# Decoder block: three attention kinds, cross attention, convolutional gated feed-forward

A Trainium2 kernel in Tile, and a series of changes to it. Each change is traced through the code, then its result is given.

Weights stream as `Piece` objects through a ring of four `raw` tiles loaded on the SP queue; ACT copies each half piece into a float32r `hi` tile and DVE subtracts to form `lo`, four halves ahead of PE. The main loop makes one step per half piece: new `hi` copies, the functions registered by `before`, the matching `lo` subtractions, the step's matmuls, then the functions registered by `after`. Through self-attention, projection sums use five `acc` banks of PSUM, while scores, transposes and head outputs share three `at` banks. Group A's projections fill steps 0 to 35, group C's 36 to 71 and group B's 72 to 95, so `startA` is 36, `startC` 72 and `startB` 88, and each self-attention head's stages are placed at steps counted from these. Tile adds the semaphores, and a tile that needs a slot waits until an earlier tile of its tag has had its last read.

## The inputs

The reference program's inputs, by name, type and shape:

~~~text
x: float32 [1, 256, 2048]
mem: float32 [1, 256, 2048]
w_in: float32 [1, 2048, 6144]
w_out: float32 [1, 2048, 2048]
g_mix: float32 [1, 2048]
diff_lambda: float32 [1, 4, 64]
diff_subln: float32 [1, 128]
rel_bias_table: float32 [32, 16]
g_cross: float32 [1, 2048]
g_mem: float32 [1, 2048]
w_cq: float32 [1, 2048, 512]
w_ckv: float32 [1, 2048, 1024]
w_co: float32 [1, 512, 2048]
g_ffn: float32 [1, 2048]
w_up: float32 [1, 2048, 11264]
conv_w: float32 [1, 3, 5632]
conv_b: float32 [1, 5632]
w_down: float32 [1, 5632, 2048]
g_final: float32 [2048]
~~~

## The kernel

This version passes the check below.

~~~python
import math
from contextlib import ExitStack
import numpy as np
import concourse.bass as bass
import concourse.tile as tile
from concourse import mybir
from concourse.masks import make_identity
from concourse._compat import with_exitstack
F32 = mybir.dt.float32
F32R = mybir.dt.float32r
AF = mybir.ActivationFunctionType
ALU = mybir.AluOpType
AX = mybir.AxisListType
P = 128
D = 2048
S = 256
NT = 2
KD = D // P
HA, HB, HC = 6, 4, 6
NH = HA + HB + HC
DFF = 5632
KF = DFF // P
CW = 3
NMH = 4
MW = NMH * P
NBUCK = 32
EPS = 1e-6
NEG = -1.0e30
LAM_INIT = 0.8 - 0.6 * math.exp(-0.3 * 0)
HALF = 1024
NRAW = 4
NSPLIT = 5
LEAD = 4
NACC = 5
MIX, MEM, CROSS, FFN = range(4)
BUCKET_AT = list(range(17)) + [22, 30, 40, 54, 73, 99, 134, 182, 246]
RL = 384
def bias_constants():
    dist = 255 - np.arange(RL)
    bucket = np.searchsorted(np.array(BUCKET_AT), np.maximum(dist, 0), side="right") - 1
    onehot = np.zeros((NBUCK, RL), np.float32)
    onehot[bucket, np.arange(RL)] = dist >= 0
    add = np.full((NH, RL), NEG, np.float32)
    add[: HA + HB, dist >= 0] = 0.0
    times = (dist <= 128).astype(int) + (dist % 4 == 0) + (dist % 16 == 0)
    seen = (dist >= 0) & (times > 0)
    add[HA + HB :, seen] = np.log(times[seen].astype(np.float64)).astype(np.float32)
    return onehot, add
@with_exitstack
def trunk(ctx, tc, x, mem, gains, w_in, w_out, diff_lambda, rel_bias_table, w_cq, w_ckv, w_co, w_up, conv, w_down,
          g_final, onehot, biasadd, out):
    nc = tc.nc
    PE, DVE, ACT, POOL, SP = nc.tensor, nc.vector, nc.scalar, nc.gpsimd, nc.sync
    PSUM = bass.MemoryType.PSUM
    cst = ctx.enter_context(tc.tile_pool(name="cst", bufs=1))
    wpool = ctx.enter_context(tc.tile_pool(name="wpool", bufs=1))
    tmp = ctx.enter_context(tc.tile_pool(name="tmp", bufs=1))
    buf0 = ctx.enter_context(tc.tile_pool(name="buf0", bufs=1))
    psum = ctx.enter_context(tc.tile_pool(name="psum", bufs=1, space=PSUM))
    dram = ctx.enter_context(tc.tile_pool(name="dram", bufs=1, space=bass.MemoryType.DRAM))
    att_ctx = ExitStack()
    buf1 = att_ctx.enter_context(tc.tile_pool(name="buf1", bufs=1))
    head_ctx = ExitStack()
    pools = {"att": head_ctx.enter_context(tc.tile_pool(name="heads", bufs=1))}
    ctx.enter_context(tc.manual_schedule())
    def acc_tile():
        return psum.tile([P, 512], F32, tag="acc", name="acc", bufs=NACC)
    def at_tile():
        return psum.tile([P, 512], F32, tag="at", name="at", bufs=8 - NACC)
    turn = [0]
    def any_tile():
        turn[0] += 1
        return (acc_tile if turn[0] % 8 < NACC else at_tile)()
    def small(n, name, bufs=4):
        return tmp.tile([P, n], F32, tag=f"sm_{name}", name=name, bufs=bufs)
    class Piece:
        def __init__(self, srcs, mm, extra=None):
            self.srcs, self.mm, self.extra = srcs, mm, extra
            self.raw = None
            self.parts = [None, None]
    pieces = []
    def wsrc(w, row0, nk, col0, ncol):
        pitch = w.shape[-1]
        return bass.AP(tensor=w.tensor, offset=w.offset + row0 * pitch + col0,
                       ap=[[pitch, P], [P * pitch, nk], [1, ncol]])
    def new_raw(p):
        if p.raw is None:
            p.raw = wpool.tile([P, 2 * HALF], F32, tag="raw", name="raw", bufs=NRAW)
    def load(p):
        new_raw(p)
        at = 0
        for src in p.srcs:
            n = 1
            for _, c in src.ap[1:]:
                n *= c
            dst = p.raw[:, at:at + n]
            if len(src.ap) == 3:
                dst = dst.rearrange("p (k n) -> p k n", k=src.ap[1][1])
            SP.dma_start(dst, src)
            at += n
        assert at == 2 * HALF
    def load_half(p, h):
        new_raw(p)
        src = p.srcs[0]
        k = src.ap[1][1] // 2
        half = bass.AP(tensor=src.tensor, offset=src.offset + h * k * src.ap[1][0],
                       ap=[list(src.ap[0]), [src.ap[1][0], k], list(src.ap[2])])
        SP.dma_start(p.raw[:, h * HALF:(h + 1) * HALF].rearrange("p (k n) -> p k n", k=k), half)
    def split_hi(p, h):
        hi = wpool.tile([P, HALF], F32R, tag="hi", name="hi", bufs=NSPLIT)
        lo = wpool.tile([P, HALF], F32R, tag="lo", name="lo", bufs=NSPLIT)
        ACT.copy(hi, p.raw[:, h * HALF:(h + 1) * HALF])
        p.parts[h] = (hi, lo)
        if p.extra is not None and h == 0:
            p.extra[0]()
    def split_lo(p, h):
        hi, lo = p.parts[h]
        DVE.tensor_tensor(lo, p.raw[:, h * HALF:(h + 1) * HALF], hi.bitcast(F32), op=ALU.subtract)
        if p.extra is not None and h == 0:
            p.extra[1]()
    pre, post = {}, {}
    def before(i, f):
        pre.setdefault(i, []).append(f)
    def after(i, f):
        post.setdefault(i, []).append(f)
    def now():
        return 2 * len(pieces)
    cur = [0]
    gT = cst.tile([P, 4 * KD + 1], F32, name="gT")
    ACT.dma_start(gT, gains)
    subg = gT[:, 4 * KD:]
    mhalf = cst.tile([P, 1], F32, name="mhalf")
    POOL.memset(mhalf, -0.5)
    ones = cst.tile([P, 1], F32, name="ones")
    POOL.memset(ones, 1.0)
    ident = cst.tile([P, P], F32, name="ident")
    make_identity(nc, ident)
    ACT.copy(small(1, "first", 1), mhalf)
    xT = cst.tile([P, KD, S], F32, name="xT")
    def rstd_of(ss, n, width, r=None):
        ms = small(width, f"ms{width}")
        DVE.tensor_scalar(ms, ss, 1.0 / n, EPS, op0=ALU.mult, op1=ALU.add)
        if r is None:
            r = small(width, f"rstd{width}")
        POOL.tensor_tensor(r, ms, mhalf.to_broadcast([P, width]) if width > 1 else mhalf, op=ALU.pow)
        return r
    def high(src, g, dst, k):
        ACT.activation(dst()[:, k, :S], src, AF.Copy, scale=gT[:, g * KD + k:g * KD + k + 1])
    def low(src, g, dst, k):
        DVE.scalar_tensor_tensor(dst()[:, k, S:], src, gT[:, g * KD + k:g * KD + k + 1], dst()[:, k, :S].bitcast(F32),
                                 op0=ALU.mult, op1=ALU.subtract)
    def put(i, src, g, dst, k):
        for j in range(2):
            after(i, lambda j=j: high(src(k + j), g, dst, k + j))
            before(i + 1, lambda j=j: low(src(k + j), g, dst, k + j))
    def xblock(k):
        return xT[:, k, :]
    rcol, rrow = {}, {}
    squares = {}
    def square_part(i, key, c, src):
        st = {}
        def square():
            tag, bufs = ("v", 2) if key == "x" else ("sq", 1) if c else ("sqsum", 2)
            st["t"] = t = pools["att"].tile([P, NT, 512], F32, tag=tag, name="sq", bufs=bufs).rearrange("p t n -> p (t n)")
            if not c:
                squares[key] = t
            ACT.activation(t, src(), AF.Square)
        after(i, square)
        if c:
            before(i + 1, lambda: DVE.tensor_tensor(squares[key], squares[key], st["t"], op=ALU.add))
    def norm_factors(i, key):
        st = {}
        def fold():
            q = squares[key]
            for n in (2 * S, S):
                DVE.tensor_tensor(q[:, :n], q[:, :n], q[:, n:2 * n], op=ALU.add)
        def total():
            st["s"] = at_tile()
            for t in range(NT):
                PE.matmul(st["s"][:, t:t + 1], squares[key][:, t * P:(t + 1) * P], ones, start=True, stop=True)
        def column():
            rcol[key] = tmp.tile([P, 2], F32, name=f"rcol_{key}")
            rstd_of(st["s"][:, :2], D, 2, rcol[key])
        def turn():
            st["p"] = at_tile()
            for t in range(NT):
                PE.matmul(st["p"][:, t * P:(t + 1) * P], rcol[key][:, t:t + 1].to_broadcast([P, P]), ident,
                          start=True, stop=True)
        def row():
            rrow[key] = tmp.tile([P, S], F32, tag="rrow", name="rrow", bufs=2)
            ACT.copy(rrow[key], st["p"][:, :S])
        before(i, fold)
        after(i, total)
        before(i + 1, column)
        after(i + 2, turn)
        after(i + 3, row)
    def square_sum(src, acc, n=512):
        junk = tmp.tile([P, 512], mybir.dt.bfloat16, tag="junk", name="junk", bufs=1)
        ACT.activation(junk[:, :n], src, AF.Square, accum_out=acc)
    def sources(w, ks, col0, ncol):
        srcs, at = [], 0
        while at < len(ks):
            n = 1
            while at + n < len(ks) and ks[at + n] == ks[at] + n:
                n += 1
            srcs.append(wsrc(w, ks[at] * P, n, col0, ncol))
            at += n
        return srcs
    def wstat_chunk(w, col0, src, evac, korder=tuple(range(KD)), bank=acc_tile, wide=True):
        accs = [None] * 4
        last = len(korder) // 4 - 1
        def mm(pi):
            def f(p, h):
                hi, lo = (a.rearrange("p (k n) -> p k n", k=2) for a in p.parts[h])
                if pi == 0 and h == 0:
                    accs[:] = [bank() for _ in range(4)]
                def high(n, j):
                    i = 4 * pi + 2 * h + j
                    w, x = hi[:, j, n * P:(n + 1) * P], src()[:, korder[i], :]
                    if wide:
                        PE.matmul(accs[n], w, x, start=(i == 0), stop=False)
                    else:
                        PE.matmul(accs[n][:, :S], w, x[:, :S], start=(i == 0), stop=False)
                        PE.matmul(accs[n][:, :S], w, x[:, S:], start=False, stop=False)
                def low(n, j):
                    i = 4 * pi + 2 * h + j
                    PE.matmul(accs[n][:, :S], lo[:, j, n * P:(n + 1) * P], src()[:, korder[i], :S], start=False,
                              stop=(i == len(korder) - 1))
                if cur[0] <= 2:
                    for f in (high, low):
                        for j in range(2):
                            for n in range(4):
                                f(n, j)
                    return
                for n in range(4):
                    for j in range(2):
                        high(n, j)
                        low(n, j)
                    if pi == last and h == 1:
                        evac(n, accs[n])
            return f
        for pi in range(last + 1):
            pieces.append(Piece(sources(w, korder[4 * pi:4 * pi + 4], col0, 512), mm(pi)))
    def astat_chunk(w, col0, ncol, src, evac, korder):
        accs = [None] * NT
        nk = 2 * HALF // ncol
        nkh = nk // 2
        last = len(korder) // nk - 1
        def mm(pi):
            def f(p, h):
                hi, lo = (a.rearrange("p (k n) -> p k n", k=nkh) for a in p.parts[h])
                for t in range(NT):
                    if pi == 0 and h == 0:
                        accs[t] = acc_tile()
                    o = accs[t][:, :ncol]
                    for j in range(nkh):
                        i = nk * pi + nkh * h + j
                        k = korder[i]
                        xh = src()[:, k, t * P:(t + 1) * P]
                        xl = src()[:, k, S + t * P:S + (t + 1) * P]
                        PE.matmul(o, xh, hi[:, j, :], start=(i == 0), stop=False)
                        PE.matmul(o, xh, lo[:, j, :], start=False, stop=False)
                        PE.matmul(o, xl, hi[:, j, :], start=False, stop=(i == len(korder) - 1))
                    if pi == last and h == 1:
                        evac(t, o)
            return f
        for pi in range(last + 1):
            pieces.append(Piece(sources(w, korder[pi * nk:(pi + 1) * nk], col0, ncol), mm(pi)))
    def merge(a):
        t = tmp.tile([P, S], F32, tag="mg", name="mg", bufs=4)
        ACT.copy(t, a[:, S:])
        DVE.tensor_tensor(t, a[:, :S], t, op=ALU.add)
        return t
    def turned(a):
        return a.rearrange("p (t n) -> p t n", t=2)[:, :, ::-1]
    def merge_to(n, place, a, scale, key, wait=0, order=lambda a: a):
        m = merge(a)
        before(cur[0] + 1 + wait + n // 2,
               lambda: DVE.scalar_tensor_tensor(place(), order(m), scale, order(rrow[key]), op0=ALU.mult,
                                                op1=ALU.mult))
    def high_low(hi, lo, x, scale=1.0):
        ACT.activation(hi, x, AF.Copy, scale=scale)
        DVE.scalar_tensor_tensor(lo, x, scale, hi.bitcast(F32), op0=ALU.mult, op1=ALU.subtract)
    qT, kT, vN = {}, {}, {}
    hT = {}
    mixed = {}
    cross = {}
    lam = small(1, "lam", 1)
    bias_dram = dram.tile([NH, RL], F32, name="bias_dram")
    BT = {}
    def load_bias(h):
        BT[h] = pools["att"].tile([P, S], F32, tag="bias", name="bias", bufs=4)
        src = bass.AP(tensor=bias_dram.tensor, offset=bias_dram.offset + h * RL, ap=[[1, P], [1, S]])
        SP.dma_start(BT[h], src)
    def store_high(h, dst, o, scale=1.0):
        ACT.activation(dst[:, h, :S], o, AF.Copy, scale=scale)
    def store_low(h, dst, o, scale=1.0):
        DVE.scalar_tensor_tensor(dst[:, h, S:], o, scale, dst[:, h, :S].bitcast(F32), op0=ALU.mult,
                                 op1=ALU.subtract)
    SEG = (slice(0, P), slice(P, 3 * P))
    def products(out, a, b, first=True, last=True):
        for i, (u, w) in enumerate(((0, 0), (0, 1), (1, 0))):
            PE.matmul(out, a[u], b[w], start=first and i == 0, stop=last and i == 2)
    def spare(n):
        return mixed["t"][:, HA + 2 * (n % 2):HA + 2 * (n % 2) + 2, :]
    def parts_high(n, h):
        for j, x in enumerate((qT[h], kT[h])):
            o = P * (1 - j)
            ACT.copy(spare(n)[:, j, o:S], x[:, o:])
    def parts_low(n, h):
        for j, x in enumerate((qT[h], kT[h])):
            o = P * (1 - j)
            DVE.tensor_tensor(spare(n)[:, j, S + o:], x[:, o:], spare(n)[:, j, o:S].bitcast(F32),
                              op=ALU.subtract)
    def scores(n, h, rows):
        sps = [at_tile() for _ in rows]
        for sp, r in zip(sps, rows):
            PE.matmul(sp[:, SEG[0]], qT[h][r, :P], kT[h][r, :P], start=True, stop=True)
        def rest():
            for i, (u, v) in enumerate(((0, 0), (0, 1), (1, 0))):
                for sp, r in zip(sps, rows):
                    w = spare(n)[r]
                    PE.matmul(sp[:, SEG[1]], w[:, 0, u * S + P:(u + 1) * S], w[:, 1, v * S:(v + 1) * S],
                              start=(i == 0), stop=(i == 2))
        last.append(rest)
        return sps
    last = []
    def rest_of_scores():
        for f in last:
            f()
        last.clear()
    def biased(sp, b, nm):
        s = pools["att"].tile([P, RL], F32, tag="s", name="s", bufs=3)
        m = small(2, "m")
        for t, bt in enumerate((b[:, P:], b)):
            DVE.tensor_tensor_reduce(out=s[:, SEG[t]], in0=sp[:, SEG[t]], in1=bt, scale=1.0, scalar=-3.0e38,
                                     op0=ALU.add, op1=ALU.max, accum_out=m[:, t:t + 1])
        DVE.tensor_scalar_mul(nm, m, -1.0)
        return s
    def exps(s, nm, l):
        for t in range(2):
            ACT.activation(s[:, SEG[t]], s[:, SEG[t]], AF.Exp, bias=nm[:, t:t + 1], accum_out=l[:, t:t + 1])
    def transposed(s):
        pt = at_tile()
        for j in range(3):
            PE.transpose(pt[:, j * P:(j + 1) * P], s[:, j * P:(j + 1) * P], ident)
        return pt
    def copied(pt):
        t = pools["att"].tile([P, RL], F32, tag="pt", name="pt", bufs=4)
        ACT.copy(t.rearrange("p (j n) -> p j n", j=3), pt[:, :3 * P].rearrange("p (j n) -> p j n", j=3)[:, :, ::-1])
        return t
    def set_in(st, key, f):
        st[key] = f()
    def plain_head(i, itr, ipv, n, h, v, vcol):
        st = {}
        def softmax():
            st["nm"], st["l"] = small(2, "nm"), small(2, "l2")
            st["s"] = biased(st["sp"], BT[h], st["nm"])
        def normal():
            r = small(2, "r2")
            DVE.reciprocal(r, st["l"])
            for t in range(2):
                DVE.tensor_scalar_mul(st["s"][:, SEG[t]], st["s"][:, SEG[t]], r[:, t:t + 1])
        def pv():
            pt, vv = st["pt"], vN[v]
            st["o"] = o = at_tile()
            c = slice(vcol * P, (vcol + 1) * P)
            PE.matmul(o[:, :S], vv[:, 0, c], pt[:, :S], start=True, stop=False)
            PE.matmul(o[:, P:S], vv[:, 1, c], pt[:, S:3 * P], start=False, stop=True)
        after(i - 1, lambda: parts_high(n, h))
        before(i, lambda: parts_low(n, h))
        after(i, lambda: set_in(st, "sp", lambda: scores(n, h, [slice(0, P)])[0]))
        before(i + 1, softmax)
        after(i + 1, lambda: exps(st["s"], st["nm"], st["l"]))
        before(i + 2, normal)
        after(itr, lambda: set_in(st, "tp", lambda: transposed(st["s"])))
        after(itr + 1, lambda: set_in(st, "pt", lambda: copied(st["tp"])))
        j = ipv
        after(j, pv)
        after(j + 1, lambda: store_high(h, mixed["t"], st["o"][:, :S]))
        before(j + 2, lambda: store_low(h, mixed["t"], st["o"][:, :S]))
    def diff_head(i, n, h, v, vcol):
        st = {}
        def score():
            st["sp"] = scores(n, h, [slice(0, 64), slice(64, P)])
        def softmax():
            st["nm"], st["l"] = small(4, "nm4"), small(4, "l4")
            st["s"] = [biased(st["sp"][c], BT[h], st["nm"][:, 2 * c:2 * c + 2]) for c in range(2)]
        def exp():
            for c in range(2):
                exps(st["s"][c], st["nm"][:, 2 * c:2 * c + 2], st["l"][:, 2 * c:2 * c + 2])
        def normal():
            r, rl = small(4, "r4"), small(2, "rl")
            DVE.reciprocal(r, st["l"])
            DVE.tensor_scalar_mul(rl, r[:, 2:], lam)
            s0, s1 = st["s"]
            for t in range(2):
                DVE.tensor_scalar_mul(s1[:, SEG[t]], s1[:, SEG[t]], rl[:, t:t + 1])
            for t in range(2):
                DVE.scalar_tensor_tensor(s0[:, SEG[t]], s0[:, SEG[t]], r[:, t:t + 1], s1[:, SEG[t]],
                                         op0=ALU.mult, op1=ALU.subtract)
        def pv():
            pt, vv = st["pt"], vN[v]
            st["o"] = o = at_tile()
            c = slice(vcol * P, (vcol + 1) * P)
            PE.matmul(o[:, :P], pt[:, :P], vv[:, 0, c], start=True, stop=True)
            PE.matmul(o[:, P:S], pt[:, P:S], vv[:, 0, c], start=True, stop=False)
            PE.matmul(o[:, P:S], pt[:, S:3 * P], vv[:, 1, c], start=False, stop=True)
        def square():
            st["ss"] = small(2, "ss2")
            for t in range(2):
                square_sum(st["o"][:, t * P:(t + 1) * P], st["ss"][:, t:t + 1], P)
        def factor():
            st["r"] = rstd_of(st["ss"], P, 2)
        def subnorm():
            st["on"] = pools["att"].tile([P, S], F32, tag="on", name="on", bufs=2)
            for t in range(2):
                DVE.tensor_scalar_mul(st["on"][:, t * P:(t + 1) * P], st["o"][:, t * P:(t + 1) * P],
                                      st["r"][:, t:t + 1])
        def turn():
            st["ot"] = at_tile()
            for t in range(2):
                PE.transpose(st["ot"][:, t * P:(t + 1) * P], st["on"][:, t * P:(t + 1) * P], ident)
        after(i - 1, lambda: parts_high(n, h))
        before(i, lambda: parts_low(n, h))
        after(i, score)
        before(i + 1, softmax)
        after(i + 1, exp)
        before(i + 2, normal)
        after(i + 3, lambda: set_in(st, "tp", lambda: transposed(st["s"][0])))
        after(i + 4, lambda: set_in(st, "pt", lambda: copied(st["tp"])))
        after(i + 6, pv)
        after(i + 7, square)
        before(i + 8, factor)
        before(i + 9, subnorm)
        after(i + 9, turn)
        after(i + 10, lambda: store_high(h, mixed["t"], st["ot"][:, :S], subg))
        before(i + 11, lambda: store_low(h, mixed["t"], st["ot"][:, :S], subg))
    def cross_head(i, h, ipv):
        st = {}
        def score():
            st["sp"] = sp = (acc_tile if h % 2 else at_tile)()
            q, k = qT["x", h], kT["x", h]
            for t in range(2):
                products(sp[:, t * S:(t + 1) * S], [q[:, u, t * P:(t + 1) * P] for u in range(2)],
                         [k[:, u, :] for u in range(2)])
        def maxima():
            m, st["nm"] = small(2, "m"), small(2, "nm")
            DVE.tensor_reduce(m, st["sp"].rearrange("p (t n) -> p t n", t=2), axis=AX.X, op=ALU.max)
            DVE.tensor_scalar_mul(st["nm"], m, -1.0)
        def exp():
            st["s"] = pools["att"].tile([P, 512], F32, tag="s", name="s", bufs=3)
            st["l"] = small(2, "l2")
            for t in range(2):
                sl = slice(t * S, (t + 1) * S)
                ACT.activation(st["s"][:, sl], st["sp"][:, sl], AF.Exp, bias=st["nm"][:, t:t + 1],
                               accum_out=st["l"][:, t:t + 1])
        def normal():
            r = small(2, "r2")
            DVE.reciprocal(r, st["l"])
            for t in range(2):
                sl = slice(t * S, (t + 1) * S)
                DVE.tensor_scalar_mul(st["s"][:, sl], st["s"][:, sl], r[:, t:t + 1])
        def turn():
            st["tp"] = (acc_tile if h % 2 else at_tile)()
            for t in range(2):
                for kb in range(2):
                    PE.transpose(st["tp"][:, (2 * kb + t) * P:(2 * kb + t + 1) * P],
                                 st["s"][:, (2 * t + kb) * P:(2 * t + kb + 1) * P], ident)
        pt = [lambda u=u: cross["t"][:, NMH + 2 * h + u, :] for u in range(2)]
        def low():
            DVE.tensor_tensor(pt[1](), st["tp"], pt[0]().bitcast(F32), op=ALU.subtract)
        def pv():
            vv = [cross["t"][:, 3 * NMH + 2 * u:3 * NMH + 2 * u + 2, h * P:(h + 1) * P] for u in range(2)]
            st["o"] = o = at_tile()
            for kb in range(2):
                products(o[:, :S], [x[:, kb, :] for x in vv], [x()[:, kb * S:(kb + 1) * S] for x in pt],
                         kb == 0, kb == 1)
            high_low(cross["t"][:, h, :S], cross["t"][:, h, S:], o[:, :S])
        after(i, score)
        before(i + 1, maxima)
        after(i + 1, exp)
        before(i + 2, normal)
        after(i + 2, turn)
        after(i + 3, lambda: ACT.copy(pt[0](), st["tp"]))
        before(i + 4, low)
        after(ipv, pv)
    def group(col0, nheads, h0, tag, qscale):
        def put(dst, h, scale):
            def f(n, a):
                dst[h] = t = pools["att"].tile([P, S], F32, tag="qk", name="qk", bufs=16)
                late = 6 if cur[0] < KD // 2 else 0
                if dst is qT:
                    merge_to(n, lambda: t.rearrange("p (t n) -> p t n", t=2), a, scale, "x", late, turned)
                else:
                    merge_to(n, lambda: t, a, scale, "x", late)
            return f
        puts = [put(qT, h0 + i, qscale) for i in range(nheads)] + [put(kT, h0 + i, 1.0) for i in range(nheads)]
        for c in range(2 * nheads // 4):
            wstat_chunk(w_in, col0 + c * 512, lambda: hT["h"], lambda n, a, c=c: puts[4 * c + n](n, a))
        vcol = col0 + 2 * nheads * P
        done = 0
        while done < nheads * P:
            ncol = min(512, nheads * P - done)
            key = (tag, done // 512)
            def evac(t, o, key=key, ncol=ncol):
                if t == 0:
                    vN[key] = pools["att"].tile([P, NT, 512], F32, tag="v", name="v", bufs=2)
                ACT.activation(vN[key][:, t, :ncol], o, AF.Copy, scale=rcol["x"][:, t:t + 1])
            astat_chunk(w_in, vcol + done, ncol, lambda: hT["h"], evac, list(range(KD)))
            done += ncol
    A0, B0, C0 = 0, 3 * HA * P, 3 * (HA + HB) * P
    group(A0, HA, 0, "A", 64 ** -0.5)
    startA = now()
    group(C0, HC, HA + HB, "C", P ** -0.5)
    startC = now()
    group(B0, HB, HA, "B", P ** -0.5)
    startB = now() - 8
    order = []
    for h in range(HA):
        i = startA - 2 + 6 * h
        order.append((i, h))
        diff_head(i, h, h, ("A", h // 4), h % 4)
    for j in range(HC):
        i = startC - 2 + 3 * j
        order.append((i, HA + HB + j))
        plain_head(i, i + 3, i + 6, HA + j, HA + HB + j, ("C", j // 4), j % 4)
    for j, at in enumerate(((3, 5, 8), (3, 5, 9), (6, 8, 12), (6, 9, 12))):
        i, itr, ipv = (startB + a for a in at)
        order.append((i, HA + j))
        plain_head(i, itr, ipv, HA + HC + j, HA + j, ("B", 0), j)
    for i in range(startA - 2, startB + 9):
        after(i, rest_of_scores)
    for i, h in order:
        after(i - 6, lambda h=h: load_bias(h))
    def add_out(c, wide=True):
        def evac(n, a):
            xk = xT[:, 4 * c + n, :]
            if wide:
                DVE.tensor_tensor(xk, a[:, S:], xk, op=ALU.add)
            DVE.tensor_tensor(xk, a[:, :S], xk, op=ALU.add)
        return evac
    def xpart(c):
        return xT[:, 4 * c:4 * c + 4, :].rearrange("p k n -> p (k n)")
    korder = list(range(HA)) + list(range(HA + HB, NH)) + list(range(HA, HA + HB))
    wstat_chunk(w_out, 0, lambda: mixed["t"], add_out(0), korder)
    memdone = now()
    for c in range(1, 4):
        wstat_chunk(w_out, c * 512, lambda: mixed["t"], add_out(c), korder)
    memx = {}
    def load_mem(i):
        memx[i] = pools["att"].tile([P, 4, S], F32, tag="mem", name="memx", bufs=1)
        SP.dma_start(memx[i], mem[:, 4 * i:4 * i + 4, :])
    def new_mem():
        hT["mem"] = buf0.tile([P, KD, 2 * S], F32R, tag="hT", name="hT")
    def open_cross():
        head_ctx.close()
        pools.update(att=att_ctx.enter_context(tc.tile_pool(name="cross", bufs=1)))
    after(memdone - 1, open_cross)
    after(memdone - 1, lambda: load_mem(0))
    before(memdone, new_mem)
    for i in range(4):
        at = memdone + 2 + 6 * i
        for c in range(2):
            put(at + c, lambda k, i=i: memx[i][:, k - 4 * i, :], MEM, lambda: hT["mem"], 4 * i + 2 * c)
        square_part(at + 1, "mem", i, lambda i=i: memx[i].rearrange("p k n -> p (k n)"))
        if i:
            after(at - 3, lambda i=i: load_mem(i))
    startX = now()
    norm_factors(memdone + 23, "mem")
    for c in range(4):
        square_part(memdone + 8 * c, "x1", c, lambda c=c: xpart(c))
    norm_factors(startX + 2, "x1")
    wstat_chunk(w_ckv, 0, lambda: hT["mem"], lambda n, a: put_qk(kT, n, a, 1.0, "mem"))
    def put_qk(dst, n, a, scale, key):
        m = merge(a)
        i = cur[0] + 1 + n // 2
        dst["x", n] = w = pools["att"].tile([P, 2, S], F32R, tag="qk", name="qk", bufs=2 * NMH)
        before(i, lambda: DVE.scalar_tensor_tensor(m, m, scale, rrow[key], op0=ALU.mult, op1=ALU.mult))
        after(i, lambda: ACT.copy(w[:, 0, :], m))
        before(i + 1, lambda: DVE.tensor_tensor(w[:, 1, :], m, w[:, 0, :].bitcast(F32), op=ALU.subtract))
    def new_h1():
        hT["h1"] = buf1.tile([P, KD, 2 * S], F32R, tag="hT", name="hT")
    before(startX, new_h1)
    for i in range(8):
        put(startX + i, xblock, CROSS, lambda: hT["h1"], 2 * i)
    wstat_chunk(w_cq, 0, lambda: hT["h1"], lambda n, a: put_qk(qT, n, a, P ** -0.5, "x1"))
    startV = now()
    def new_cross():
        cross["t"] = buf1.tile([P, KD, 2 * S], F32R, tag="hT", name="hT")
    def evac_v(u):
        def f(t, o):
            hi, lo = (cross["t"][:, 3 * NMH + 2 * w + t, u * S:(u + 1) * S] for w in range(2))
            high_low(hi, lo, o, rcol["mem"][:, t:t + 1])
        return f
    before(startV + 1, new_cross)
    for u in range(2):
        astat_chunk(w_ckv, MW + u * S, S, lambda: hT["mem"], evac_v(u), list(range(KD)))
    for h in range(NMH):
        cross_head(startV + (1, 1, 2, 2)[h], h, startV + (5, 6, 7, 7)[h])
    startO = now()
    for c in range(4):
        wstat_chunk(w_co, c * 512, lambda: cross["t"], add_out(c, False), list(range(NMH)), wide=False)
    startF = now()
    ffn = {}
    def new_h2():
        hT["h2"] = buf0.tile([P, KD, 2 * S], F32R, tag="hT", name="hT")
    before(startO + 1, new_h2)
    for c in range(8):
        put(startO + 2 + c, xblock, FFN, lambda: hT["h2"], 2 * c)
    for c in range(4):
        square_part(startO + 2 * c + 3, "x2", c, lambda c=c: xpart(c))
    def open_ffn():
        att_ctx.close()
        f = ctx.enter_context(tc.tile_pool(name="ffn", bufs=1))
        ffn["p"] = f
        ffn["a"] = f.tile([P, KF, S], F32, name="a")
    after(startF + 6, open_ffn)
    norm_factors(startF + 3, "x2")
    gate = {}
    def evac_g(c, n, a):
        m = merge(a)
        k = 4 * c + n
        def conv():
            DVE.tensor_tensor(m, m, rrow["x2"], op=ALU.mult)
            gate[k] = y = ffn["p"].tile([P, S], F32, tag="y", name="y", bufs=6)
            DVE.tensor_scalar(y, m, convT[:, k, CW - 1:CW], convT[:, k, CW:CW + 1], op0=ALU.mult, op1=ALU.add)
            for j in range(1, CW):
                DVE.scalar_tensor_tensor(y[:, j:], m[:, :S - j], convT[:, k, CW - 1 - j:CW - j], y[:, j:],
                                         op0=ALU.mult, op1=ALU.add)
        before(cur[0] + 1 + n, conv)
        after(cur[0] + 1 + n, lambda: ACT.activation(gate[k], gate[k], AF.Silu))
    def evac_u(c, n, a):
        m = merge(a)
        k = 4 * c + n
        def gated():
            DVE.tensor_tensor(m, m, rrow["x2"], op=ALU.mult)
            DVE.tensor_tensor(ffn["a"][:, k, :], m, gate.pop(k), op=ALU.mult)
        before(cur[0] + 1 + n, gated)
    for c in range(DFF // 512):
        wstat_chunk(w_up, c * 512, lambda: hT["h2"], lambda n, a, c=c: evac_g(c, n, a),
                    bank=any_tile)
        wstat_chunk(w_up, DFF + c * 512, lambda: hT["h2"], lambda n, a, c=c: evac_u(c, n, a),
                    bank=any_tile)
    def turn_back(i, c):
        st = []
        def turn():
            for t in range(NT):
                st.append(any_tile())
                for j in range(4):
                    PE.transpose(st[t][:, j * P:(j + 1) * P], xT[:, 4 * c + j, t * P:(t + 1) * P], ident)
        def back():
            for t in range(NT):
                ACT.copy(xtok(t, c), st[t])
        after(i, turn)
        after(i + 1, back)
    def xtok(t, c):
        return xT[:, 4 * c + 2 * t:4 * c + 2 * t + 2, :].rearrange("p k n -> p (k n)")
    for c in range(4):
        turn_back(startF + 20 + 8 * c, c)
    outs = {}
    parts = {}
    TAIL = 2
    def a_high(k):
        f = ffn["p"]
        hi = f.tile([P, S], F32R, tag="ah", name="ah", bufs=4)
        lo = f.tile([P, S], F32R, tag="al", name="al", bufs=4)
        ACT.copy(hi, ffn["a"][:, k, :])
        parts[k] = hi, lo
    def a_low(k):
        hi, lo = parts[k]
        DVE.tensor_tensor(lo, ffn["a"][:, k, :], hi.bitcast(F32), op=ALU.subtract)
    def down_mm(p, k, h, t, n):
        hi, lo = p.parts[h]
        ah, al = (a[:, t * P:(t + 1) * P] for a in parts[k])
        o = outs[t, 2 * h + n]
        wh, wl = hi[:, n * 512:(n + 1) * 512], lo[:, n * 512:(n + 1) * 512]
        PE.matmul(o, ah, wh, start=(k == 0), stop=False)
        PE.matmul(o, ah, wl, start=False, stop=False)
        PE.matmul(o, al, wh, start=False, stop=(k == KF - 1))
    ss3 = small(8, "ss3", 1)
    fin = {}
    def finish(n, t, og, r):
        col = slice(n * 512, (n + 1) * 512)
        if t and n % 2:
            DVE.scalar_tensor_tensor(og[:, col], xtok(t, n), r, gfin["t"][:, col], op0=ALU.mult, op1=ALU.mult)
        elif t or n < 2:
            ACT.activation(og[:, col], og[:, col], AF.Copy, scale=r)
        else:
            (DVE, POOL)[n - 2].tensor_scalar_mul(og[:, col], og[:, col], r)
        SP.dma_start(out[t * P:(t + 1) * P, col], og[:, col])
    def down(k):
        def f(p, h):
            if k == 0 and h == 0:
                for t in range(NT):
                    for n in range(4):
                        outs[t, n] = any_tile()
            fin[k] = p
            if k < KF - TAIL:
                for t in range(NT):
                    for n in range(2):
                        down_mm(p, k, h, t, n)
            elif k == KF - 1 and h == 1:
                done = None
                for t in range(NT):
                    og = wpool.tile([P, 2 * HALF], F32, tag="raw", name="raw", bufs=NRAW)
                    ms = small(2, "msf")
                    ss = ss3[:, 4 * t:4 * t + 4]
                    for n in range(4):
                        for kk in range(KF - TAIL, KF):
                            down_mm(fin[kk], kk, n // 2, t, n % 2)
                        col = slice(n * 512, (n + 1) * 512)
                        xc = xtok(t, n)
                        DVE.tensor_tensor(xc, outs[t, n], xc, op=ALU.add)
                        square_sum(xc, ss[:, n:n + 1])
                        if done:
                            for m in ((3, 0, 1), (2,), (), ())[n]:
                                finish(m, *done)
                        gains = ((), (0,), (), (2,)) if t else ((0,), (1,), (2,), (3,))
                        for m in gains[n]:
                            col = slice(m * 512, (m + 1) * 512)
                            DVE.tensor_tensor(og[:, col], xtok(t, m), gfin["t"][:, col], op=ALU.mult)
                    DVE.reduce_sum(ms[:, 0:1], ss[:, :3], axis=AX.X)
                    DVE.tensor_scalar(ms[:, 0:1], ms[:, 0:1], 1.0 / D, EPS, op0=ALU.mult, op1=ALU.add)
                    DVE.scalar_tensor_tensor(ms[:, 1:2], ss[:, 3:4], 1.0 / D, ms[:, 0:1], op0=ALU.mult, op1=ALU.add)
                    r = small(1, "rfin")
                    POOL.tensor_tensor(r, ms[:, 1:2], mhalf, op=ALU.pow)
                    done = t, og, r
                for n in range(4):
                    finish(n, *done)
        return f
    for k in range(KF):
        src = bass.AP(tensor=w_down.tensor, offset=w_down.offset + k * P * D, ap=[[D, P], [1, D]])
        pieces.append(Piece([src], down(k), (lambda k=k: a_high(k), lambda k=k: a_low(k))))
    gfin = {}
    def load_final():
        gfin["t"] = ffn["p"].tile([P, D], F32, name="gfin")
        SP.dma_start(gfin["t"], bass.AP(tensor=g_final.tensor, offset=g_final.offset, ap=[[0, P], [1, D]]))
    after(startF + 10, load_final)
    def load_x(a, n):
        SP.dma_start(xT[:, a:a + n, :], x[:, a:a + n, :])
    def load_block(p, k):
        new_raw(p)
        src = p.srcs[0]
        SP.dma_start(p.raw[:, k * 512:(k + 1) * 512],
                     bass.AP(tensor=src.tensor, offset=src.offset + k * src.ap[1][0],
                             ap=[list(src.ap[0]), list(src.ap[2])]))
    load_x(0, 2)
    load_block(pieces[0], 0)
    load_block(pieces[0], 1)
    load_x(2, 2)
    load_half(pieces[0], 1)
    load_x(4, 4)
    load_half(pieces[1], 0)
    load_half(pieces[1], 1)
    load_x(8, 4)
    load_half(pieces[2], 0)
    load_half(pieces[2], 1)
    load_x(12, 4)
    warm = acc_tile()
    for _ in range(24):
        PE.transpose(warm[:, :P], ident, ident)
    hT["h"] = buf0.tile([P, KD, 2 * S], F32R, tag="hT", name="hT")
    def put_x(k):
        for f in (high, low):
            for j in range(2):
                f(xblock(k + j), MIX, lambda: hT["h"], k + j)
    def split(i):
        split_hi(pieces[i // 2], i % 2)
        split_lo(pieces[i // 2], i % 2)
    put_x(0)
    p = pieces[0]
    p.parts[0] = hi, lo = [wpool.tile([P, HALF], F32R, tag=t, name=t, bufs=NSPLIT) for t in ("hi", "lo")]
    for j in range(2):
        c = slice(j * 512, (j + 1) * 512)
        ACT.copy(hi[:, c], p.raw[:, c])
        DVE.tensor_tensor(lo[:, c], p.raw[:, c], hi[:, c].bitcast(F32), op=ALU.subtract)
    put_x(2)
    split(1)
    load(pieces[3])
    nload = 4
    for i in range(6):
        after(i, lambda i=i: (put_x(2 * i + 4), split(i + 2)))
    for c in range(4):
        square_part(c + 5, "x", c, lambda c=c: xpart(c))
    norm_factors(10, "x")
    mixed["t"] = buf1.tile([P, KD, 2 * S], F32R, tag="hT", name="hT")
    table = cst.tile([NBUCK, NH], F32, name="table")
    convT = cst.tile([P, KF, CW + 1], F32, name="convT")
    oh = pools["att"].tile([P, RL], F32, tag="s", name="s", bufs=3)[:NBUCK]
    badd = pools["att"].tile([P, RL], F32, tag="s", name="s", bufs=3)[:NH]
    lp = pools["att"].tile([P, S], F32, tag="on", name="on", bufs=2).rearrange("p (a b) -> p a b", a=4)
    def load_small():
        SP.dma_start(table, rel_bias_table)
        SP.dma_start(oh, onehot)
        SP.dma_start(badd, biasadd)
        SP.dma_start(lp, bass.AP(tensor=diff_lambda.tensor, offset=diff_lambda.offset, ap=[[0, P], [64, 4], [1, 64]]))
        SP.dma_start(convT, conv)
    after(6, load_small)
    def setup_small():
        DVE.tensor_scalar_mul(subg, subg, 1.0 - LAM_INIT)
        e = small(2, "lamsum", 1)
        for i in range(2):
            j = tmp.tile([P, 64], F32, tag="lj", name="lj", bufs=1)
            DVE.tensor_tensor_reduce(out=j, in0=lp[:, 2 * i, :], in1=lp[:, 2 * i + 1, :], scale=1.0, scalar=0.0,
                                     op0=ALU.mult, op1=ALU.add, accum_out=e[:, i:i + 1])
        ACT.activation(e, e, AF.Exp)
        DVE.tensor_tensor(lam, e[:, 0:1], e[:, 1:2], op=ALU.subtract)
        DVE.tensor_scalar_add(lam, lam, LAM_INIT)
        pr = at_tile()
        PE.matmul(pr[:NH, :RL], table, oh, start=True, stop=True)
        rev = pools["att"].tile([P, RL], F32, tag="s", name="s", bufs=3)[:NH]
        DVE.tensor_tensor(rev, pr[:NH, :RL], badd, op=ALU.add)
        POOL.dma_start(bias_dram, rev)
    after(15, setup_small)
    nsplit = 8
    for i in range(2 * len(pieces)):
        cur[0] = i
        new = []
        while nsplit < min(2 * len(pieces), i + 1 + LEAD if i > 2 else 0):
            while nload < len(pieces) and nload <= nsplit // 2 + NRAW - 2:
                load(pieces[nload])
                nload += 1
            new.append((pieces[nsplit // 2], nsplit % 2))
            nsplit += 1
        for p, h in new:
            split_hi(p, h)
        for f in pre.pop(i, []):
            f()
        for p, h in new:
            split_lo(p, h)
        pieces[i // 2].mm(pieces[i // 2], i % 2)
        for f in post.pop(i, []):
            f()
    assert not pre and not post, (sorted(pre), sorted(post))
def packed(a):
    return a.reshape(-1, P, a.shape[-1]).transpose(1, 0, 2)
def kernel(**inputs):
    import concourse.bacc as bacc
    from concourse.bass_utils import run_bass_kernel_spmd
    v = {name: np.asarray(a) for name, a in inputs.items()}
    gains = np.concatenate([packed(v[n][0][:, None])[:, :, 0] for n in ("g_mix", "g_mem", "g_cross", "g_ffn")]
                           + [v["diff_subln"][0][:, None]], axis=1)
    conv = packed(np.concatenate([v["conv_w"][0], v["conv_b"]], axis=0).T)
    onehot, add = bias_constants()
    arrays = {"x": packed(v["x"][0].T), "mem": packed(v["mem"][0].T), "gains": gains, "w_in": v["w_in"][0],
              "w_out": v["w_out"][0], "diff_lambda": v["diff_lambda"][0], "rel_bias_table": v["rel_bias_table"],
              "w_cq": v["w_cq"][0], "w_ckv": v["w_ckv"][0], "w_co": v["w_co"][0], "w_up": v["w_up"][0],
              "conv": conv, "w_down": v["w_down"][0], "g_final": v["g_final"], "onehot": onehot, "biasadd": add}
    arrays = {f"in_{name}": np.ascontiguousarray(a) for name, a in arrays.items()}
    nc = bacc.Bacc("TRN2", target_bir_lowering=False, num_devices=1)
    args = [nc.dram_tensor(name, a.shape, mybir.dt.from_np(a.dtype), kind="ExternalInput").ap()
            for name, a in arrays.items()]
    args.append(nc.dram_tensor("out_0", (S, D), F32, kind="ExternalOutput").ap())
    with tile.TileContext(nc) as tc:
        trunk(tc, *args)
    r = run_bass_kernel_spmd(nc, [arrays], core_ids=[0])
    return np.asarray(r.results[0]["out_0"]).reshape(1, S, D)
~~~

## The check

Each version is built for the chip and then run in the instruction-level simulator with its race detector on. The run must end, and the outputs must be finite and agree with the reference within bounds. A version can fail by a data race (a PSUM bank conflict among them), a semaphore race, a deadlock, NaN or inf, wrong values, a read of memory that it has not written, or a refusal by the build. The simulator fills memory that was never written with NaN and refuses most reads of bytes that still belong to an earlier tile. Tile gives a tile its slot at its first write; tiles of one tag take their slots in the order in which the code first writes them, while other ready work may be reordered; a deadlock over slots is found when the kernel is built.

## Change 1, to the kernel above

~~~diff
--- before.py
+++ after.py
@@ -33,6 +33,7 @@
 LEAD = 4
 NACC = 5
 MIX, MEM, CROSS, FFN = range(4)
+GCOLS = 128
 BUCKET_AT = list(range(17)) + [22, 30, 40, 54, 73, 99, 134, 182, 246]
 RL = 384
 def bias_constants():
@@ -47,7 +48,7 @@
     add[HA + HB :, seen] = np.log(times[seen].astype(np.float64)).astype(np.float32)
     return onehot, add
 @with_exitstack
-def trunk(ctx, tc, x, mem, gains, w_in, w_out, diff_lambda, rel_bias_table, w_cq, w_ckv, w_co, w_up, conv, w_down,
+def trunk(ctx, tc, x, mem, w_in, w_out, diff_lambda, rel_bias_table, w_cq, w_ckv, w_co, w_up, conv, w_down,
           g_final, onehot, biasadd, out):
     nc = tc.nc
     PE, DVE, ACT, POOL, SP = nc.tensor, nc.vector, nc.scalar, nc.gpsimd, nc.sync
@@ -126,17 +127,16 @@
     def now():
         return 2 * len(pieces)
     cur = [0]
-    gT = cst.tile([P, 4 * KD + 1], F32, name="gT")
-    ACT.dma_start(gT, gains)
+    xin = cst.tile([P, GCOLS + KD * S], F32, name="xin")
+    gT = xin[:, :4 * KD + 1]
     subg = gT[:, 4 * KD:]
+    xT = xin[:, GCOLS:].rearrange("p (k n) -> p k n", k=KD)
     mhalf = cst.tile([P, 1], F32, name="mhalf")
     POOL.memset(mhalf, -0.5)
     ones = cst.tile([P, 1], F32, name="ones")
     POOL.memset(ones, 1.0)
     ident = cst.tile([P, P], F32, name="ident")
     make_identity(nc, ident)
-    ACT.copy(small(1, "first", 1), mhalf)
-    xT = cst.tile([P, KD, S], F32, name="xT")
     def rstd_of(ss, n, width, r=None):
         ms = small(width, f"ms{width}")
         DVE.tensor_scalar(ms, ss, 1.0 / n, EPS, op0=ALU.mult, op1=ALU.add)
@@ -429,10 +429,10 @@
         before(i + 2, normal)
         after(i + 3, lambda: set_in(st, "tp", lambda: transposed(st["s"][0])))
         after(i + 4, lambda: set_in(st, "pt", lambda: copied(st["tp"])))
-        after(i + 6, pv)
-        after(i + 7, square)
-        before(i + 8, factor)
-        before(i + 9, subnorm)
+        after(i + 5, pv)
+        after(i + 6, square)
+        before(i + 7, factor)
+        before(i + 8, subnorm)
         after(i + 9, turn)
         after(i + 10, lambda: store_high(h, mixed["t"], st["ot"][:, :S], subg))
         before(i + 11, lambda: store_low(h, mixed["t"], st["ot"][:, :S], subg))
@@ -738,25 +738,31 @@
         SP.dma_start(gfin["t"], bass.AP(tensor=g_final.tensor, offset=g_final.offset, ap=[[0, P], [1, D]]))
     after(startF + 10, load_final)
     def load_x(a, n):
-        SP.dma_start(xT[:, a:a + n, :], x[:, a:a + n, :])
-    def load_block(p, k):
+        c = slice(GCOLS + a * S if a else 0, GCOLS + (a + n) * S)
+        SP.dma_start(xin[:, c], x[:, c])
+    def load_block(eng, p, k):
         new_raw(p)
         src = p.srcs[0]
-        SP.dma_start(p.raw[:, k * 512:(k + 1) * 512],
-                     bass.AP(tensor=src.tensor, offset=src.offset + k * src.ap[1][0],
-                             ap=[list(src.ap[0]), list(src.ap[2])]))
+        eng.dma_start(p.raw[:, k * 512:(k + 1) * 512],
+                      bass.AP(tensor=src.tensor, offset=src.offset + k * src.ap[1][0],
+                              ap=[list(src.ap[0]), list(src.ap[2])]))
     load_x(0, 2)
-    load_block(pieces[0], 0)
-    load_block(pieces[0], 1)
+    load_block(ACT, pieces[0], 0)
+    load_block(SP, pieces[0], 1)
+    ACT.copy(small(1, "first", 1), mhalf)
     load_x(2, 2)
     load_half(pieces[0], 1)
-    load_x(4, 4)
+    load_x(4, 2)
     load_half(pieces[1], 0)
+    load_x(6, 2)
     load_half(pieces[1], 1)
     load_x(8, 4)
     load_half(pieces[2], 0)
     load_half(pieces[2], 1)
     load_x(12, 4)
+    hold = wpool.tile([P, 2 * HALF], F32, tag="raw", name="raw", bufs=NRAW)
+    POOL.memset(hold[:, :1], 0.0)
+    before(8, lambda: DVE.tensor_copy(small(1, "held", 1), hold[:, :1]))
     warm = acc_tile()
     for _ in range(24):
         PE.transpose(warm[:, :P], ident, ident)
@@ -839,11 +845,13 @@
     import concourse.bacc as bacc
     from concourse.bass_utils import run_bass_kernel_spmd
     v = {name: np.asarray(a) for name, a in inputs.items()}
-    gains = np.concatenate([packed(v[n][0][:, None])[:, :, 0] for n in ("g_mix", "g_mem", "g_cross", "g_ffn")]
-                           + [v["diff_subln"][0][:, None]], axis=1)
+    gains = [packed(v[n][0][:, None])[:, :, 0] for n in ("g_mix", "g_mem", "g_cross", "g_ffn")]
+    x = np.zeros((P, GCOLS + KD * S), np.float32)
+    x[:, :4 * KD + 1] = np.concatenate(gains + [v["diff_subln"][0][:, None]], axis=1)
+    x[:, GCOLS:] = packed(v["x"][0].T).reshape(P, -1)
     conv = packed(np.concatenate([v["conv_w"][0], v["conv_b"]], axis=0).T)
     onehot, add = bias_constants()
-    arrays = {"x": packed(v["x"][0].T), "mem": packed(v["mem"][0].T), "gains": gains, "w_in": v["w_in"][0],
+    arrays = {"x": x, "mem": packed(v["mem"][0].T), "w_in": v["w_in"][0],
               "w_out": v["w_out"][0], "diff_lambda": v["diff_lambda"][0], "rel_bias_table": v["rel_bias_table"],
               "w_cq": v["w_cq"][0], "w_ckv": v["w_ckv"][0], "w_co": v["w_co"][0], "w_up": v["w_up"][0],
               "conv": conv, "w_down": v["w_down"][0], "g_final": v["g_final"], "onehot": onehot, "biasadd": add}
~~~

The change packs the gains and `x` into one tile `xin`, splits early loads between queues, parks a `hold` tile in the `raw` ring until a `tensor_copy` at step 8, and runs the differential heads' `pv`, `square`, `factor` and `subnorm` one step earlier. Two things are to be checked: whether every `raw` load can get its slot while `hold` lives, and whether the earlier `pv` fits the three `at` banks.

`NRAW` is 4, and the preamble first writes the `raw` tiles of pieces 0, 1, 2 and then `hold`. `load(pieces[3])` follows `split(1)`, so piece 0 is fully read by then. Step 4 loads pieces 4, 5 and 6. Pieces 1 and 2 were split after steps 0 to 3. Piece 6 takes the slot of piece 3 or piece 4, last split after step 5 and in step 5, and piece 7, loaded in step 6, takes the other. Piece 6 is first split in step 8. Piece 8 is loaded there, with piece 5 done in step 7. No load needs `hold` to end.

A differential head starts at i = 34 + 6h. Its `pt` is copied after i + 4, ahead of `pv` after i + 5. After i + 6 that output and the next head's two score tiles fill the three banks; the previous turned tile was last read before i + 5. `biased` frees two banks before i + 7 and `subnorm` the third before i + 8. After step 73 the last `turn`, one C transpose and one C score take exactly three.

Verdict: it passes the check.

Result: the version passed the check.

## Change 2, on top of change 1

~~~diff
--- before.py
+++ after.py
@@ -312,23 +312,13 @@
             o = P * (1 - j)
             DVE.tensor_tensor(spare(n)[:, j, S + o:], x[:, o:], spare(n)[:, j, o:S].bitcast(F32),
                               op=ALU.subtract)
-    def scores(n, h, rows):
-        sps = [at_tile() for _ in rows]
-        for sp, r in zip(sps, rows):
-            PE.matmul(sp[:, SEG[0]], qT[h][r, :P], kT[h][r, :P], start=True, stop=True)
-        def rest():
-            for i, (u, v) in enumerate(((0, 0), (0, 1), (1, 0))):
-                for sp, r in zip(sps, rows):
-                    w = spare(n)[r]
-                    PE.matmul(sp[:, SEG[1]], w[:, 0, u * S + P:(u + 1) * S], w[:, 1, v * S:(v + 1) * S],
-                              start=(i == 0), stop=(i == 2))
-        last.append(rest)
-        return sps
-    last = []
-    def rest_of_scores():
-        for f in last:
-            f()
-        last.clear()
+    def scores(n, h, lo=0, hi=P):
+        sp = at_tile()
+        PE.matmul(sp[:, SEG[0]], qT[h][lo:hi, :P], kT[h][lo:hi, :P], start=True, stop=True)
+        w = spare(n)[lo:hi]
+        products(sp[:, SEG[1]], [w[:, 0, u * S + P:(u + 1) * S] for u in range(2)],
+                 [w[:, 1, u * S:(u + 1) * S] for u in range(2)])
+        return sp
     def biased(sp, b, nm):
         s = pools["att"].tile([P, RL], F32, tag="s", name="s", bufs=3)
         m = small(2, "m")
@@ -351,7 +341,7 @@
         return t
     def set_in(st, key, f):
         st[key] = f()
-    def plain_head(i, itr, ipv, n, h, v, vcol):
+    def plain_head(i, n, h, v, vcol, ipv=0):
         st = {}
         def softmax():
             st["nm"], st["l"] = small(2, "nm"), small(2, "l2")
@@ -369,20 +359,20 @@
             PE.matmul(o[:, P:S], vv[:, 1, c], pt[:, S:3 * P], start=False, stop=True)
         after(i - 1, lambda: parts_high(n, h))
         before(i, lambda: parts_low(n, h))
-        after(i, lambda: set_in(st, "sp", lambda: scores(n, h, [slice(0, P)])[0]))
+        after(i, lambda: set_in(st, "sp", lambda: scores(n, h)))
         before(i + 1, softmax)
         after(i + 1, lambda: exps(st["s"], st["nm"], st["l"]))
         before(i + 2, normal)
-        after(itr, lambda: set_in(st, "tp", lambda: transposed(st["s"])))
-        after(itr + 1, lambda: set_in(st, "pt", lambda: copied(st["tp"])))
-        j = ipv
+        after(i + 3, lambda: set_in(st, "tp", lambda: transposed(st["s"])))
+        after(i + 4, lambda: set_in(st, "pt", lambda: copied(st["tp"])))
+        j = max(i + 5, ipv)
         after(j, pv)
         after(j + 1, lambda: store_high(h, mixed["t"], st["o"][:, :S]))
         before(j + 2, lambda: store_low(h, mixed["t"], st["o"][:, :S]))
     def diff_head(i, n, h, v, vcol):
         st = {}
         def score():
-            st["sp"] = scores(n, h, [slice(0, 64), slice(64, P)])
+            st["sp"] = [scores(n, h, 64 * c, 64 * c + 64) for c in range(2)]
         def softmax():
             st["nm"], st["l"] = small(4, "nm4"), small(4, "l4")
             st["s"] = [biased(st["sp"][c], BT[h], st["nm"][:, 2 * c:2 * c + 2]) for c in range(2)]
@@ -518,19 +508,16 @@
     startB = now() - 8
     order = []
     for h in range(HA):
-        i = startA - 2 + 6 * h
+        i = startA + (0, 6, 11, 17, 22, 28)[h]
         order.append((i, h))
         diff_head(i, h, h, ("A", h // 4), h % 4)
     for j in range(HC):
-        i = startC - 2 + 3 * j
-        order.append((i, HA + HB + j))
-        plain_head(i, i + 3, i + 6, HA + j, HA + HB + j, ("C", j // 4), j % 4)
-    for j, at in enumerate(((3, 5, 8), (3, 5, 9), (6, 8, 12), (6, 9, 12))):
-        i, itr, ipv = (startB + a for a in at)
+        order.append((startC + 3 * j, HA + HB + j))
+        plain_head(startC + 3 * j, HA + j, HA + HB + j, ("C", j // 4), j % 4)
+    for j in range(HB):
+        i = startB + (1, 3, 4, 6)[j]
         order.append((i, HA + j))
-        plain_head(i, itr, ipv, HA + HC + j, HA + j, ("B", 0), j)
-    for i in range(startA - 2, startB + 9):
-        after(i, rest_of_scores)
+        plain_head(i, HA + HC + j, HA + j, ("B", 0), j, startB + 8)
     for i, h in order:
         after(i - 6, lambda h=h: load_bias(h))
     def add_out(c, wide=True):
@@ -760,9 +747,6 @@
     load_half(pieces[2], 0)
     load_half(pieces[2], 1)
     load_x(12, 4)
-    hold = wpool.tile([P, 2 * HALF], F32, tag="raw", name="raw", bufs=NRAW)
-    POOL.memset(hold[:, :1], 0.0)
-    before(8, lambda: DVE.tensor_copy(small(1, "held", 1), hold[:, :1]))
     warm = acc_tile()
     for _ in range(24):
         PE.transpose(warm[:, :P], ident, ident)
~~~

The change makes `scores` issue all its matmuls at once for one row range, drops `rest_of_scores` and `hold`, and gives the A, C and B heads new steps. Two things are to be checked: whether the overlapping B heads' `at` tiles can each get one of three banks without a circular wait, and whether each `spare(n)` half is fully read before later `parts_high` or `store_high` calls overwrite it.

The B heads score after steps 89, 91, 92 and 94, transpose three steps later, and run `pv` after 96, 96, 97 and 99. After 92 the last C head's output, the first B transpose and the third B score take three free banks. After 96 two outputs join the third head's transpose, which is copied in that same step. After 97 the third head's output takes the bank so freed, and the fourth head's transpose is a fourth request. It waits for `store_low` of one of the first two outputs on DVE before 98, fed by ACT `store_high` after 97. Neither needs PE work behind that transpose, so no circle closes.

`spare(n)` is blocks 6 and 7 for even n, 8 and 9 for odd n, and `scores` now reads its half entirely after i. The closest reuses are n = 12 read after 89 with n = 14 written after 91, and n = 13 read after 91 with n = 15 written after 93. `store_high` reaches blocks 6 and 7 after 97, and 8 and 9 after 98 and 100; the last reads stand after 92 and 94.

Verdict: it passes the check.

Result: the version passed the check.

## Change 3, to the kernel above

~~~diff
--- before.py
+++ after.py
@@ -518,7 +518,7 @@
     startB = now() - 8
     order = []
     for h in range(HA):
-        i = startA - 2 + 6 * h
+        i = startA + 6 * h
         order.append((i, h))
         diff_head(i, h, h, ("A", h // 4), h % 4)
     for j in range(HC):
~~~

The change starts every differential head two steps later and leaves the plain heads and the `rest_of_scores` range where they were. Two things are to be checked: whether the last `pv` reading `vN["A", 1]` frees its `v` slot in time for the write of `vN["C", 1]`, and whether the last differential head and the first C heads can share the three `at` banks.

`vN["A", 1]` serves heads 4 and 5. Head 5 now starts at 36 + 30 = 66, so its `pv` stands after step 72. `vN["C", 1]` is first written by `evac` inside step 71. Tag `v` has two slots, held by `vN["A", 1]` and `vN["C", 0]`, so that ACT write waits for this `pv`.

The two `accs` of `astat_chunk` are read only by that `evac` and keep two of five `acc` banks. Step 72 opens a `wstat_chunk` with four: three get banks, and the first matmul on the fourth waits. The kernel's `tc.manual_schedule()` keeps PE's instructions in the order in which the code writes them, and `pv` stands behind step 72's matmuls. So the `v` write waits for `pv`, `pv` for the fourth `acc` bank, that bank for `evac`, and `evac` is the `v` write. `tc.manual_schedule()` keeps ACT's instructions in the order written too, so later `split_hi` copies stop and the `raw` ring fills.

After step 70 three `at` tiles live: head 4's turned output, head 5's transpose and the first C score. All have been read before step 72, so the `at` banks do not close the circle.

Verdict: it deadlocks.

Result: the version deadlocked.

~~~text
DeadlockException: Deadlock detected!
Tile v_2304 (needed by I-2305, InstActivation from kernel.py::509) is waiting for a slot of tag 'v' (without tag= or offset=, a tile's tag is its name) of pool 'heads' (bufs=2); all of that tag's slots are held by v_1065, v_2134.
Tile acc_2334 (needed by I-2347, InstMatmult from kernel.py::221) is waiting for a slot of tag 'acc' (without tag= or offset=, a tile's tag is its name) of pool 'psum' (bufs=5); all of that tag's slots are held by acc_2172, acc_2185, acc_2331, acc_2332, acc_2333.
Tile raw_2464 (needed by I-2465, InstDMACopy from kernel.py::99) is waiting for a slot of tag 'raw' (without tag= or offset=, a tile's tag is its name) of pool 'wpool' (bufs=4); all of that tag's slots are held by raw_2154, raw_2238, raw_2321, raw_2395.
[cut]
~~~

## Change 4, to the kernel above

~~~diff
--- before.py
+++ after.py
@@ -522,14 +522,14 @@
         order.append((i, h))
         diff_head(i, h, h, ("A", h // 4), h % 4)
     for j in range(HC):
-        i = startC - 2 + 3 * j
+        i = startC + 3 * j
         order.append((i, HA + HB + j))
         plain_head(i, i + 3, i + 6, HA + j, HA + HB + j, ("C", j // 4), j % 4)
-    for j, at in enumerate(((3, 5, 8), (3, 5, 9), (6, 8, 12), (6, 9, 12))):
+    for j, at in enumerate(((2, 5, 8), (2, 5, 9), (6, 8, 12), (6, 9, 12))):
         i, itr, ipv = (startB + a for a in at)
         order.append((i, HA + j))
         plain_head(i, itr, ipv, HA + HC + j, HA + j, ("B", 0), j)
-    for i in range(startA - 2, startB + 9):
+    for i in range(startA, startB + 9):
         after(i, rest_of_scores)
     for i, h in order:
         after(i - 6, lambda h=h: load_bias(h))
~~~

The change starts the C heads two steps later, moves the first two B heads' scores one step earlier, and begins the `rest_of_scores` calls at `startA` instead of `startA - 2`. Two things are to be checked: whether each head's `SEG[1]` score columns are written before `biased` reads them, and whether the C and B heads' `at` tiles fit three banks around `startB + 2`.

`scores` writes only `SEG[0]` when called and appends `rest` to `last`; the `SEG[1]` matmuls run at the next `rest_of_scores`. Differential head 0 still starts at `startA - 2` = 34, so its `score` runs after step 34 and its `softmax` before step 35. `range(startA, startB + 9)` begins at 36. With t = 1, `biased` therefore reads `sp[:, SEG[1]]`, columns 128 to 383, before step 35, while their matmuls are issued after step 36.

The earlier `at` tiles wrote 2 columns, 256 columns, and 384 columns on 16 partitions. No bank has columns 256 to 383 written beyond partition 15, so the read meets unwritten memory. A chip would compute from whatever the bank held before. The other heads start at step 40 or later, inside the range.

After `startB + 2` = 90 four `at` tiles are asked for: a C output, the last C transpose and two B scores. The fourth waits for ACT's `copied` after step 91, which needs no PE work behind that score. That place holds; head 0 alone breaks the kernel, long before step 90.

Verdict: it reads memory that it has not written, or goes out of bounds.

Result: the version read memory that it had not written, or went out of bounds.

~~~text
RuntimeError: Attempt to read data for psum tensor at_1053 (id: 21) accessed memory that's uninitialized
~~~

## Change 5, to the kernel above

~~~diff
--- before.py
+++ after.py
@@ -518,14 +518,14 @@
     startB = now() - 8
     order = []
     for h in range(HA):
-        i = startA - 2 + 6 * h
+        i = startA + 6 * h
         order.append((i, h))
         diff_head(i, h, h, ("A", h // 4), h % 4)
     for j in range(HC):
-        i = startC - 2 + 3 * j
+        i = startC + 3 * j
         order.append((i, HA + HB + j))
         plain_head(i, i + 3, i + 6, HA + j, HA + HB + j, ("C", j // 4), j % 4)
-    for j, at in enumerate(((3, 5, 8), (3, 5, 9), (6, 8, 12), (6, 9, 12))):
+    for j, at in enumerate(((2, 5, 8), (2, 5, 9), (6, 8, 12), (6, 9, 12))):
         i, itr, ipv = (startB + a for a in at)
         order.append((i, HA + j))
         plain_head(i, itr, ipv, HA + HC + j, HA + j, ("B", 0), j)
~~~

The change starts the differential and C heads two steps later and the first two B heads' scores one step earlier, with the `rest_of_scores` range unchanged. Two things are to be checked: whether the C and B heads' `at` tiles fit three banks around `startB + 2`, and whether the `v` slot of `vN["A", 1]` is released by its last `pv` without waiting on work behind the `vN["C", 1]` write.

After `startB + 2` = 90 the code asks for four `at` tiles: the `pv` output of the C head begun at 84, the transpose of the one begun at 87, and two B scores. The tiles of step 87 have all been read before 90, so the first three get banks. The second B score waits for ACT's `copied` after step 91, which frees the transpose and needs no PE work behind that score. The banks suffice there.

`vN["A", 1]` is last read by differential head 5, which starts at 66 and runs `pv` after step 72. `evac` in step 71 first writes `vN["C", 1]`, while `vN["A", 1]` and `vN["C", 0]` hold both `v` slots. ACT stops there, and the two `accs` that `evac` reads stay in place. Step 72 wants four more `acc` banks with three left, so the fourth tile's first matmul waits for `evac`. `tc.manual_schedule()` keeps PE's instructions in the order written, and `pv` comes behind this one. The circle is `v` slot, `pv`, fourth `acc` bank, `evac`, `v` slot; `raw` stalls behind ACT's held copies.

Verdict: it deadlocks.

Result: the version deadlocked.

~~~text
DeadlockException: Deadlock detected!
Tile v_2286 (needed by I-2287, InstActivation from kernel.py::509) is waiting for a slot of tag 'v' (without tag= or offset=, a tile's tag is its name) of pool 'heads' (bufs=2); all of that tag's slots are held by v_1065, v_2134.
Tile acc_2314 (needed by I-2327, InstMatmult from kernel.py::221) is waiting for a slot of tag 'acc' (without tag= or offset=, a tile's tag is its name) of pool 'psum' (bufs=5); all of that tag's slots are held by acc_2170, acc_2183, acc_2311, acc_2312, acc_2313.
Tile raw_2447 (needed by I-2448, InstDMACopy from kernel.py::99) is waiting for a slot of tag 'raw' (without tag= or offset=, a tile's tag is its name) of pool 'wpool' (bufs=4); all of that tag's slots are held by raw_2152, raw_2236, raw_2303, raw_2376.
[cut]
~~~

## Change 6, on top of change 1

~~~diff
--- before.py
+++ after.py
@@ -429,10 +429,10 @@
         before(i + 2, normal)
         after(i + 3, lambda: set_in(st, "tp", lambda: transposed(st["s"][0])))
         after(i + 4, lambda: set_in(st, "pt", lambda: copied(st["tp"])))
-        after(i + 5, pv)
-        after(i + 6, square)
-        before(i + 7, factor)
-        before(i + 8, subnorm)
+        after(i + 6, pv)
+        after(i + 7, square)
+        before(i + 8, factor)
+        before(i + 9, subnorm)
         after(i + 9, turn)
         after(i + 10, lambda: store_high(h, mixed["t"], st["ot"][:, :S], subg))
         before(i + 11, lambda: store_low(h, mixed["t"], st["ot"][:, :S], subg))
@@ -518,7 +518,7 @@
     startB = now() - 8
     order = []
     for h in range(HA):
-        i = startA - 2 + 6 * h
+        i = startA + 6 * h
         order.append((i, h))
         diff_head(i, h, h, ("A", h // 4), h % 4)
     for j in range(HC):
@@ -529,7 +529,7 @@
         i, itr, ipv = (startB + a for a in at)
         order.append((i, HA + j))
         plain_head(i, itr, ipv, HA + HC + j, HA + j, ("B", 0), j)
-    for i in range(startA - 2, startB + 9):
+    for i in range(startA, startB + 9):
         after(i, rest_of_scores)
     for i, h in order:
         after(i - 6, lambda h=h: load_bias(h))
~~~

The change puts the differential heads' `pv`, `square`, `factor` and `subnorm` back one step, starts those heads two steps later, and begins the `rest_of_scores` calls at `startA`. Two things are to be checked: whether every head's deferred `SEG[1]` matmuls still run before its `softmax`, and whether the last `pv` on `vN["A", 1]` can run before the write of `vN["C", 1]` needs its `v` slot.

Differential heads now start at 36, 42, up to 66, C heads at 70 to 85 and B heads at 91 and 94. `range(startA, startB + 9)` covers steps 36 to 96, so each start lies inside. `rest_of_scores` is registered after all heads, so in each step it runs behind that step's `scores`, and `softmax` stands before the following step. Every `SEG[1]` is written before `biased` reads it.

Head 5 starts at 66, and its `pv`, back at i + 6, stands after step 72. It is the last reader of `vN["A", 1]`. In step 71 `evac` first writes `vN["C", 1]`, but `vN["A", 1]` and `vN["C", 0]` hold the two `v` slots, so ACT waits. The pair of `accs` awaiting `evac` holds two of five `acc` banks; step 72's `wstat_chunk` fills three, and its fourth tile waits. `tc.manual_schedule()` keeps PE's instructions in the order written, so `pv` cannot pass that matmul. `evac` waits for `pv`, `pv` for the fourth bank, the bank for `evac`. Later `split_hi` copies queue behind `evac` on ACT, so the four `raw` slots stay taken too.

Verdict: it deadlocks.

Result: the version deadlocked.

~~~text
DeadlockException: Deadlock detected!
Tile v_2307 (needed by I-2308, InstActivation from kernel.py::509) is waiting for a slot of tag 'v' (without tag= or offset=, a tile's tag is its name) of pool 'heads' (bufs=2); all of that tag's slots are held by v_1068, v_2137.
Tile acc_2337 (needed by I-2350, InstMatmult from kernel.py::221) is waiting for a slot of tag 'acc' (without tag= or offset=, a tile's tag is its name) of pool 'psum' (bufs=5); all of that tag's slots are held by acc_2175, acc_2188, acc_2334, acc_2335, acc_2336.
Tile raw_2467 (needed by I-2468, InstDMACopy from kernel.py::100) is waiting for a slot of tag 'raw' (without tag= or offset=, a tile's tag is its name) of pool 'wpool' (bufs=4); all of that tag's slots are held by raw_2157, raw_2241, raw_2324, raw_2398.
[cut]
~~~
